# A change to a kernel

A Trainium2 kernel in raw Bass. Each change is traced through the code before it is run; then its result is given, and at the end why.

## The inputs

From the reference program:

~~~python
D_MODEL = 2048
BATCH = 1
SEQ = 256
DEPTH = 1
DEC_BATCH = 1
DEC_SEQ = 64
PAST_LEN = 256
CHUNK = 64
M_HEADS = 8
M_DK = 128
M_DV = 128
F_BIAS = 3.0
A_HEADS = 8
A_KV = 2
A_DH = 128
I_HEADS = 8
I_DH = 64
TOPK_MAX = 256
Q_BLOCK = 128
N_MEM = 256
C_HEADS = 4
C_DH = 256
N_BRANCH = 3
BRANCH_W = 1024
D_FF = 5632
CONV_W = 3
ROPE_THETA = 500000.0
ROPE_FRAC = 4
EPS = 1e-6
NEG = -1e30
IN_SPLITS = (M_HEADS * M_DK, M_HEADS * M_DK, M_HEADS * M_DV, M_HEADS * M_DV, M_HEADS, M_HEADS,
             A_HEADS * A_DH, A_KV * A_DH, A_KV * A_DH, I_HEADS * I_DH, I_DH, I_HEADS,
             C_HEADS * C_DH, N_BRANCH * D_MODEL)
IN_WIDTH = sum(IN_SPLITS)
kernel_name = "hybrid_mlstm_dsa_memxattn_convffn_step"
_drawn_inputs = setup_inputs
def setup_inputs(seed: int = 0) -> dict:
    key = jax.random.key(seed)
    ks = jax.random.split(key, 28)
    f32 = jnp.float32
    def nrm(k, shape, scale=1.0):
        return jax.random.normal(k, shape, f32) * scale
    F2 = 2 * D_FF
    return {
        "x_prompt": nrm(ks[0], (BATCH, SEQ, D_MODEL)),
        "x_sample": nrm(ks[1], (DEC_BATCH, DEC_SEQ, D_MODEL)),
        "mem_prompt": nrm(ks[2], (BATCH, N_MEM, D_MODEL)),
        "cache_dsa_k": nrm(ks[3], (DEPTH, DEC_BATCH, PAST_LEN, A_KV, A_DH)),
        "cache_dsa_v": nrm(ks[4], (DEPTH, DEC_BATCH, PAST_LEN, A_KV, A_DH)),
        "cache_dsa_kidx": nrm(ks[5], (DEPTH, DEC_BATCH, PAST_LEN, I_DH)),
        "state_mlstm_C": nrm(ks[6], (DEPTH, DEC_BATCH, M_HEADS, M_DV, M_DK), M_DK ** -0.5),
        "state_mlstm_n": nrm(ks[7], (DEPTH, DEC_BATCH, M_HEADS, M_DK), M_DK ** -0.5),
        "state_mlstm_m": nrm(ks[8], (DEPTH, DEC_BATCH, M_HEADS)),
        "state_ffn_conv": nrm(ks[9], (DEPTH, DEC_BATCH, CONV_W - 1, F2)),
        "cache_mem_k": nrm(ks[10], (DEPTH, DEC_BATCH, N_MEM, C_HEADS, C_DH)),
        "cache_mem_v": nrm(ks[11], (DEPTH, DEC_BATCH, N_MEM, C_HEADS, C_DH)),
        "g_mix": 1.0 + nrm(ks[12], (DEPTH, D_MODEL), 0.05),
        "w_in": nrm(ks[13], (DEPTH, D_MODEL, IN_WIDTH), D_MODEL ** -0.5),
        "b_igate": nrm(ks[14], (DEPTH, M_HEADS), 0.1),
        "b_fgate": F_BIAS + nrm(ks[15], (DEPTH, M_HEADS), 0.5),
        "w_branch": nrm(ks[16], (DEPTH, N_BRANCH, BRANCH_W, D_MODEL), BRANCH_W ** -0.5),
        "w_out": nrm(ks[17], (DEPTH, D_MODEL, D_MODEL), D_MODEL ** -0.5),
        "g_mem": 1.0 + nrm(ks[18], (DEPTH, D_MODEL), 0.05),
        "w_mem_kv": nrm(ks[19], (DEPTH, D_MODEL, 2 * C_HEADS * C_DH), D_MODEL ** -0.5),
        "g_ffn": 1.0 + nrm(ks[20], (DEPTH, D_MODEL), 0.05),
        "w_up": nrm(ks[21], (DEPTH, D_MODEL, F2), D_MODEL ** -0.5),
        "conv_w": nrm(ks[22], (DEPTH, CONV_W, F2), CONV_W ** -0.5),
        "conv_b": nrm(ks[23], (DEPTH, F2), 0.02),
        "w_down": nrm(ks[24], (DEPTH, D_FF, D_MODEL), D_FF ** -0.5),
        "g_final": 1.0 + nrm(ks[25], (D_MODEL,), 0.05),
    }
def setup_inputs(seed=0):
    import zlib
    import numpy as np
    out = dict(_drawn_inputs(seed))
    spreads = {}
    factors = {'conv_b': 4.487}
    for name, (base, spread) in spreads.items():
        noise = np.random.default_rng([zlib.crc32(name.encode()), seed]).standard_normal(out[name].shape)
        drawn = base * np.exp(spread * noise) if base else spread * noise
        out[name] = __import__('jax').numpy.asarray(drawn.astype(out[name].dtype))
    for name, factor in factors.items():
        out[name] = (out[name] * factor).astype(out[name].dtype)
    return out
~~~

## The kernel

This version passes the check below. Parts that the changes do not touch are left out, as marked.

~~~python
from contextlib import ExitStack, contextmanager
import numpy as np
import concourse.bass as bass
from concourse import mybir
F32 = mybir.dt.float32
F32R = mybir.dt.float32r
ACT = mybir.ActivationFunctionType
ALU = mybir.AluOpType
AX = mybir.AxisListType
ds = bass.ds
P = 128
D = 2048
TP, TS = 256, 64
T = TP + TS
PAST = 256
SS = PAST + TS
CH = 64
NCH = T // CH
KT = D // P
MH, AH, IH, CHD = 8, 8, 8, 4
NMEM = 256
# ... lines 22 to 40 left out
UK = 8
LEAD = 2
U_C, T_C = 0, 0
# ... lines 44 to 52 left out
X_ROWS = (P, P, TS)
KEYS = P + TP
Y_BATCHES = ((0, 0), (0, 1), (1, 0), (1, 1), (2, 0), (2, 1), (0, 2), (0, 3), (1, 2), (1, 3))
X_0, X_2, X_4, X_E = 0, TP, KEYS, KEYS + CH
X_I = X_E
XW = X_I + CH
BRANCHES = (0, 2, 1)
KV_UNITS = [u for n in range(4) for u in (("k", 0, n), ("v", 0, 2 * n), ("k", 1, n), ("v", 0, 2 * n + 1))]
KV_UNITS += [("k", 2, n) for n in range(4)] + [("v", 1, n) for n in range(8)] + [("k", 3, n) for n in range(4)]
KV_LAST = {(kind, h): j for j, (kind, h, n) in enumerate(KV_UNITS)}
U_CQ, T_CQ = len(KV_UNITS), CHD
MEM_SUM, MEM_ROW, X_SUM, X_ROW = 12, 14, 19, 21
WARM = 24
# ... lines 66 to 71 stand in the diff
CW = C_ADM + KEYS
C_FIRST = 384
SWAP128 = [(n + 16) % 32 for n in range(32)]
SWAP64 = [(n + 8) % 16 if n < 16 else n for n in range(32)]
# ... lines 76 to 96 left out
class Steps:
    def __init__(self, eng, sem):
        self.eng, self.sem, self.n, self.base = eng, sem, 0, 0
    def did(self, ins):
        ins.then_inc(self.sem, 1)
        self.n += 1
    def settle(self):
        self.eng.wait_ge(self.sem, self.base + self.n)
# ... lines 105 to 112 left out
class Place:
# ... lines 114 to 121 left out
    def through(self, j):
        return self.lap * RING + (self.u + j + 1 + RING)
    def split(self, j):
        return self.lap * RING + (self.u + j + 1)
    def bank(self, t):
        return (self.t + t) % 2
    def bank_free(self, t):
        return self.pair + ((self.t + t) // 2 + 1)
    def bank_read(self, t):
        return self.pair + ((self.t + t) // 2 + 2)
# ... lines 132 to 134 left out
def layer(nc, a, o):
    with ExitStack() as ctx:
        BASE = (nc.sbuf_base + 63) // 64 * 64
        END = nc.sbuf_usable_end - BASE
        R_RING = 0
        R_XN = R_RING + 3 * RING * UK * P * 4
        R_BC = R_XN + 2 * KT * T * 4
        R_BA = R_BC + 2 * 8 * T * 4
        R_BB = R_BA + 2 * 8 * T * 4
        R_K = R_BB + 2 * 8 * T * 4
        R_S = R_K + CW * 4
        R_W = R_S + 4224
        def at(name, off, shape, dt=F32):
            size = int(np.prod(shape)) * 4
            assert off + size <= END, name
            return nc.alloc_sbuf_tensor_at(name, [P] + shape, dt, offset=BASE + off)
        class Region:
            def __init__(self, off, end):
                self.off, self.end = off, end
            def __call__(self, name, shape, dt=F32):
                t = at(name, self.off, shape, dt)
                self.off += (int(np.prod(shape)) * 4 + 31) // 32 * 32
                assert self.off <= self.end, (name, self.off, self.end)
                return t
# ... lines 159 to 174 left out
        WE = END
        wc = Region(R_W, WE)
        kf = wc("mem_k_features", [CHD, 2, NMEM])
        mv = wc("mem_v_tokens", [CHD, 2, 256])
        minv = wc("mem_inverse_rms", [NMEM])
        mnv = wc("mem_inverse_rms_cols", [2])
        warm = wc("sqrt_table", [2])
        pro = Region(wc.off, WE)
# ... lines 183 to 185 left out
        memT = at("memT", R_XN, [KT, NMEM])
        sums_at = Region(R_XN + KT * NMEM * 4, R_BC)
# ... lines 188 to 190 left out
        nvar = sums_at("norm_var", [3, 4])
        diag = sums_at("inverse_diagonal", [T])
        zeros = at("zeros", R_BC, [3, P], F32R)
        mboth = at("mem_hi_lo", R_BA, [2, KT, NMEM], F32R)
# ... lines 195 to 211 stand in the diff
        rb = Region(R_BB, R_K)
        iqT = rb("index_qT", [4, T + CH])
        ki2 = rb("index_kT", [T])
# ... lines 215 to 230 stand in the diff
        DEs = wa("decays_sample", [P])
        DEi = wa("decays_inter", [2, CH])
        kw = wa("k_weighted", [2, P])
        kws = wa("k_weighted_sample", [2, P])
# ... lines 235 to 241 left out
        top8 = wb("top8", [3, 8])
# ... lines 243 to 283 left out
        psum = [ctx.enter_context(nc.psum_tensor(f"bank{n}", [P, 512], F32)) for n in range(8)]
        G, M = psum[0:2], psum[2:8]
        y_banks = M[0:5] + G
        K_BANKS = ((M[4], M[5]), (M[2], M[3]), (M[0],), (M[4], M[5]))
        def sem(name):
            return ctx.enter_context(nc.semaphore(name))
        tables_in, cache_in, gains_in, ident_in, rows_in = (sem(n) for n in ("tables_in", "cache_in", "gains_in", "identity_in",
                                                                             "rows_in"))
        mem_in, x_in = [sem(f"mem_in{n}") for n in range(4)], [sem(f"x_in{n}") for n in range(4)]
        hi_first, lo_first = (sem(n + "_first") for n in ("w_hi", "w_lo"))
        raw_in = [sem(f"raw_in{n}") for n in range(RING)]
        w_hi, w_lo, w_used = sem("w_hi"), sem("w_lo"), sem("w_used")
        bank_read = [sem("bank_read0"), sem("bank_read1")]
        act_own, dve_own = sem("act_own"), sem("dve_own")
        sp_passed, pool_passed, dve_passed = (sem(n) for n in ("sp_passed", "pool_passed", "dve_passed"))
        mm_hi, mm_lo = (sem("mem_" + n) for n in ("hi", "lo"))
        t_ones, t_zero, t_sq, t_red, t_sum, t_tot, t_inv, t_dg, t_row, x_red, x_sum, p_own = (
            sem(n) for n in ("sqrt_ones", "zeros", "squares", "mem_square_parts", "mem_square_sums", "totals", "inverse_rms", "inverse_diagonal", "inverse_rows",
                             "x_square_parts", "x_square_sums", "pool_own"))
        sums, variances, roots = sem("sums"), sem("variances"), sem("roots")
        n_x, n_hi, n_lo = sem("norm_x"), sem("norm_hi"), sem("norm_lo")
        c_pad, a_pad = sem("c_q_padding"), sem("a_padding")
        t_minv = sem("mem_inverse_row_read")
# ... lines 307 to 312 stand in the diff
            sem("b_" + n) for n in ("v_transposed", "gates_transposed", "v_tokens", "if_rows",
                                    "index_w", "swapped", "roped", "k_out", "v_out"))
        i_lg, i_relu, i_acc, i_key = (sem("i_" + n) for n in ("logits", "relu", "score", "sample_keys"))
        g_0, g_f8, g_l, g_a, g_X, g_xo, g_mo = (sem("g_" + n) for n in ("zeros", "f_rows", "ln", "ig_minus_b", "rows",
                                                                         "rows_out", "m_out"))
        a_dm, a_De, a_s0, a_vn, a_sd, a_tok, a_s1, a_dn, a_hn, a_hT, a_co, a_cn, a_ga, a_hi, a_lo, a_out = (
            sem("a_" + n) for n in ("masked", "decays", "scores", "v_tokens", "decayed", "values", "states", "denominators",
                                    "h_tokens", "h_turned", "C_prompt", "C_sample", "gated", "hi", "lo", "C_out"))
        g_e = sem("g_exp_minus_m")
        a_de, a_ds = [sem(f"a_rows_in{e}") for e in range(2)], sem("a_pair_in")
        a_tri = sem("a_pair_mask")
        r_own, q_sw, q_rope, q_sc, q_nm, q_exp, q_pn, q_pt, q_pT, q_pv, q_hi, q_lo = (
            sem("q_" + n) for n in ("rotating", "swapped", "roped", "scores", "negmax", "exp", "probs",
                                    "transposes", "pT", "values", "hi", "lo"))
        m_sum, m_hi, m_lo = (sem("m_" + n) for n in ("sum", "hi", "lo"))
        f_us, f_ext, f_c0, f_conv, f_th, f_y, f_hi, f_lo, f_rms = (
            sem("f_" + n) for n in ("state", "ext", "tap2", "conv", "tanh", "y", "hi", "lo", "rms"))
        h_sq, h_sum, h_hi, h_lo, h_g, h_last = (sem("h_" + n) for n in ("square", "square_sum", "hi", "lo", "scaled", "last_tile"))
        y_T, y_act, y_dve, y_out, u_out = (
            sem(n) for n in ("y_transposed", "y_tokens_act", "y_tokens_dve", "y_out", "u_out"))
# ... lines 333 to 344 left out
        def kv_stored(eng):
            eng.wait_ge(c_ko, 16 * CHD)
            eng.wait_ge(c_vo, 16 * CHD)
        block = ctx.enter_context(nc.Block())
        @block.sync
        def _(sp):
            def mem_chunk(n):
                sp.dma_start(memT[:, 4 * n:4 * n + 4, :].rearrange("p k t -> p (k t)"),
                             a["memT"][:, n * 4 * NMEM:(n + 1) * 4 * NMEM]).then_inc(mem_in[n], 16)
# ... lines 354 to 364 left out
            def load(pl, j, src, n=UK):
                sp.wait_ge(w_lo, pl.free(j))
                sp.sem_inc(sp_passed, 1)
# ... lines 368 to 433 left out
        def _(pe):
            pe.sem_inc(w_used, RING)
            pe.sem_inc(c_pv, 2)
            def multiply(pl, t, units, n, m=P, parts=None, each=None, c0=0, between=None):
                b = pl.bank(t)
                pe.wait_ge(bank_read[b], pl.bank_free(t))
                out = G[b][0:m, c0:n]
                for un, (j, hi, lo, k0, nk) in enumerate(units):
# ... lines 442 to 445 left out
                    pe.wait_ge(w_lo, pl.through(j))
# ... lines 447 to 454 left out
                    last.then_inc(w_used, 1)
            def tile_x(pl, t, j, each=None, c0=0):
                multiply(pl, t, [(j, xhi, xlo, 0, UK), (j + 1, xhi, xlo, UK, UK)], T, each=each, c0=c0)
            def k_unit(pl, head, j, un):
                h, l = v_units(whi, pl.slot(j)), v_units(wlo, pl.slot(j))
                for k in range(4):
                    k_ = 4 * un + k
                    if j == 0 and k == 2:
                        pe.wait_ge(w_lo, pl.through(0))
# ... lines 464 to 477 left out
                last.then_inc(w_used, 1)
            def v_unit(pl, j, un):
                h, l = (w[:, pl.slot(j), :, :].rearrange("p (k four) c -> p k (four c)", four=4) for w in (whi, wlo))
                pe.wait_ge(w_hi, pl.split(j))
                for k in range(2):
                    k_ = 2 * un + k
                    for m in range(2):
                        tok = slice(m * P, m * P + P)
                        pe.matmul(G[m][:, :], mhi[:, k_, tok], h[:, k, :], start=k_ == 0, stop=False)
                        pe.matmul(G[m][:, :], mlo[:, k_, tok], h[:, k, :], start=False, stop=False)
                    if k == 0:
                        pe.wait_ge(w_lo, pl.through(j))
                    for m in range(2):
                        last = pe.matmul(G[m][:, :], mhi[:, k_, m * P:m * P + P], l[:, k, :], start=False, stop=k_ == KT - 1)
                last.then_inc(w_used, 1)
            def turn(out, in_):
                return pe.transpose(out, in_, ident[0:in_.shape[0], 0:in_.shape[0]])
            def mm(out, lhsT, rhs, first=True, last=True):
                return pe.matmul(out, lhsT, rhs, start=first, stop=last)
            def square_sums(n, starts):
                pe.wait_ge(ident_in, 16)
                pe.wait_ge(x_sum if n else t_sum, 1)
                for u, t in enumerate(starts):
                    last = mm(M[n][:, u:u + 1], sq_sum[:, n, t:t + P], K[:, C_ONE:C_ONE + 1])
                last.then_inc(t_tot, 1)
            def inverse_rows(n, width):
# ... lines 504 to 519 stand in the diff
                for m in range(2):
                    b = M[5] if m == 0 else M[0]
                    for t in range(2):
                        turn(b[:, t * P:t * P + P], c_p[:, t, m * P:m * P + P])
# ... lines 524 to 540 stand in the diff
            pe.wait_ge(t_zero, 1)
            for n in range(WARM):
                pe.matmul(M[5][:, 0:NMEM], zeros[:, 0, :], zeros[:, 1:3, :].rearrange("p k c -> p (k c)"), start=True, stop=True)
            for j, (kind, h, un) in enumerate(KV_UNITS):
                if j == MEM_SUM:
                    square_sums(0, (0, P))
                if j == MEM_ROW:
                    inverse_rows(0, NMEM)
# ... lines 549 to 552 left out
                if kind == "v" and un == 0:
                    for m in range(2):
                        pe.wait_ge(bank_read[m], plc.bank_free(2 * h + m))
                if kind == "k" and h == 2 and un == 0:
                    pe.wait_ge(t_minv, 1)
                if kind == "k" and h == 3 and un == 0:
                    pe.wait_ge(c_kf, 1)
                if kind == "k":
                    pe.wait_ge(*((w_lo, plc.through(j)) if j else (lo_first, 1)))
# ... lines 562 to 569 left out
            for t in range(9):
# ... lines 571 to 573 left out
                if t == 4:
                    pe.wait_ge(c_lo, 2 * CHD + 2)
# ... lines 576 to 587 left out
                if t >= 5:
# ... lines 589 to 592 left out
                    for e in range(2):
                        q = 64 * e
                        mm(M[3 + e][:, 0:P], iqT[q:q + 64, n, 0:P], ki2[q:q + 64, 0:P])
                        mm(M[3 + e][:, P:KEYS], iqT[q:q + 64, n, P:TP], ki2[q:q + 64, 0:TP]).then_inc(i_lg, 1)
# ... lines 597 to 599 left out
                    for e in range(2):
                        q, b = 64 * e, M[(5, 0)[e]]
                        mm(b[:, 0:SS], iqT[q:q + 64, n, TP:TP + P], kis[q:q + 64, :]).then_inc(i_lg, 1)
            def head(i, e):
                return place(U_A + 8 * e, T_A + 4 * e, i, 16, 8)
            def a_scores(pl, i, e):
# ... lines 606 to 608 left out
                pe.wait_ge(bank_read[pl.bank(1)], pl.bank_read(1))
                pe.wait_ge(bank_read[pl.bank(2)], pl.bank_read(2))
# ... lines 611 to 765 left out
            for g in range(GROUPS):
# ... lines 767 to 772 left out
                for part in range(2):
                    for e in range(2):
                        b = pl.bank(e)
                        if part == 0:
                            pe.wait_ge(bank_read[b], pl.bank_free(e))
# ... lines 778 to 780 left out
                        pe.wait_ge(w_lo, pl.through(j))
# ... lines 782 to 788 left out
                        last.then_inc(w_used, 1)
# ... lines 790 to 794 left out
            def y_turns(n0, n1):
                for n in range(n0, n1):
# ... lines 797 to 800 left out
                    elif n >= 5:
                        pe.wait_ge(bank_read[n - 5], pl.bank_read((n - 5 - pl.bank(0)) % 2))
# ... lines 803 to 816 left out
        def _(act):
            act.dma_start(gcols[:, :, :].rearrange("p g k -> p (g k)"), a["gain_cols"]).then_inc(gains_in, 16)
            act.sem_inc(f_us, 1)
            act.sem_inc(bank_read[0], 1)
            act.sem_inc(bank_read[1], 1)
            def split(pl, *units):
                for j in units:
                    j += LEAD
                    act.wait_ge(raw_in[pl.slot(j)], pl.loads(j))
                    act.wait_ge(w_used, pl.free(j))
                    act.copy(whi[:, pl.slot(j), :, :], raw[:, pl.slot(j), :, :]).then_inc(w_hi, 1)
            def read_tile(pl, t, j, out, m=P, n=T, func=ACT.Copy, scale=1.0, bias=None):
                act.wait_ge(w_used, pl.through(j))
                kw_ = {} if bias is None else {"bias": bias}
                b = pl.bank(t)
                act.activation(out, G[b][0:m, 0:n], func, scale=scale, **kw_).then_inc(bank_read[b], 1)
# ... lines 833 to 848 left out
            def x_hi(q):
                act.wait_ge(n_x, q + 1)
                act.copy(xhi[:, 2 * q:2 * q + 2, :], xsc[:, q % 2, :, :]).then_inc(n_hi, 1)
# ... lines 852 to 855 left out
            for n in range(2):
                act.copy(whi[:, pl.slot(0), 4 * n:4 * n + 4, :], raw[:, pl.slot(0), 4 * n:4 * n + 4, :])\
# ... lines 858 to 867 left out
            def c_exps(h):
                act.wait_ge(c_nm, h + 1)
                for u in range(2):
                    act.activation(c_p[:, u, :], M[1][:, u * NMEM:(u + 1) * NMEM], ACT.Exp, scale=1.0 / 16,
                                   bias=c_st[:, 1, u:u + 1], accum_out=c_st[:, 2, u:u + 1])
                act.activation(c_p[:, 2, :], M[2][:, 0:NMEM], ACT.Exp, scale=1.0 / 16,
# ... lines 874 to 880 stand in the diff
                    act.copy(bhi[2][:, h * 2 + d, :], M[3 + d][:, 0:T]).then_inc(c_hi, 1)
            def v_tokens(p):
                act.wait_ge(t_inv, 1)
                act.wait_ge(w_used, pl.through(KV_LAST["v", p]))
                for m in range(2):
                    act.activation(mv[:, 2 * p:2 * p + 2, m, :], G[m][:, :].rearrange("p (h c) -> p h c", h=2), ACT.Identity,
                                   scale=mnv[:, m:m + 1]).then_inc(bank_read[m], 1)
                for m in range(2):
                    act.wait_ge(bank_read[m], pl.bank_read(2 * p + m))
                act.sem_inc(c_mvn, 2)
# ... lines 891 to 900 left out
            for j in range(U_CQ):
                split(pl, j)
                for f in after.get(j, ()):
                    f()
# ... lines 905 to 914 stand in the diff
            act.wait_ge(rows_in, 48)
            def relus(n):
                for e in range(2):
                    act.wait_ge(i_lg, 4 * n + e + 1)
# ... lines 919 to 921 left out
                for e in range(2):
# ... lines 923 to 925 left out
                    act.activation(rls[0:TS, e, :], M[(5, 0)[e]][0:TS, 0:SS], ACT.Relu, scale=0.125).then_inc(i_relu, 1)
            pl = place(U_B, T_B)
            for t in range(9):
                split(pl, 2 * t, 2 * t + 1)
                b = pl.bank(t)
                if 1 <= t < 7:
                    act.wait_ge(w_used, pl.through(2 * t + 1))
                if 1 <= t < 5:
                    act.copy(iqT[:, t - 1, CH:T], G[b][:, CH:T]).then_inc(bank_read[b], 1)
                elif 5 <= t < 7:
                    act.copy(kTp[:, t - 5, :], G[b][:, 0:TP])
                    act.copy(kTs[:, t - 5, PAST:SS], G[b][:, TP:T]).then_inc(bank_read[b], 1)
# ... lines 938 to 968 left out
            def a_tokens(h):
                act.wait_ge(a_s0, h + 1)
                n = 3 if h % 2 else 2
                act.copy(vt[:, 0:n, 0:P], M[1][:, 0:n * P].rearrange("p (s v) -> p s v", s=n)).then_inc(a_vn, 1)
            def a_states(h, stored):
# ... lines 974 to 976 left out
                act.copy(co[:, 0, 0:P + 1], M[3][:, 0:P + 1]).then_inc(a_co, 1)
# ... lines 978 to 989 left out
            def read_head(pl, i, t, e, n, func=ACT.Copy, scale=1.0):
                act.wait_ge(w_used, pl.through(2 * t + 1))
                b = pl.bank(t)
                act.activation(a_prompt(e, n), G[b][:, 0:TP], func, scale=scale)
                act.activation(a_sample(i, n)[:, e * CH:e * CH + CH], G[b][:, TP:T], func, scale=scale).then_inc(bank_read[b], 1)
            def a_head(i, h, e, lo, stored):
                pl = head(i, e)
                for t in range(4):
                    split(pl, 2 * t, 2 * t + 1)
                    if t == 0:
                        if h is not None:
                            a_exps(h, 1 - e)
                        if lo is not None:
                            act.wait_ge(a_lo, lo)
# ... lines 1004 to 1006 left out
                        else:
# ... lines 1008 to 1011 left out
                            act.copy(vns[0:TS, :], M[1][0:TS, 0:256]).then_inc(b_v, 1)
# ... lines 1013 to 1187 left out
        def _(dve):
# ... lines 1189 to 1201 left out
            def read_tile(pl, t, j, out, m=P, n=T):
                dve.wait_ge(w_used, pl.through(j))
                b = pl.bank(t)
                dve.tensor_copy(out, G[b][0:m, 0:n]).then_inc(bank_read[b], 1)
            def lo_part(out, x, hi, done):
                dve.tensor_tensor(out, x, f32(hi), ALU.subtract).then_inc(done, 1)
# ... lines 1208 to 1222 left out
            def square_part(n):
# ... lines 1224 to 1227 left out
                dve.tensor_tensor(sq_part[:, n, 0:NMEM], x[:, 0:NMEM], x[:, NMEM:512], ALU.add).then_inc(t_red, 1)
            def square_sum():
# ... lines 1230 to 1232 left out
                dve.tensor_tensor(sq_sum[:, 0, 0:NMEM], sq_part[:, 0, 0:NMEM], sq_part[:, 1, 0:NMEM], ALU.add).then_inc(t_sum, 1)
# ... lines 1234 to 1248 left out
            def inverse_row(n, out, width):
# ... lines 1250 to 1252 left out
                if n == 0:
                    dve.sem_inc(t_minv, 1)
            def k_features(h):
                dve.wait_ge(w_used, pl.through(KV_LAST["k", h]))
                if len(K_BANKS[h]) == 1:
                    for e in range(2):
                        last = dve.tensor_tensor(kf[:, h, e, :], K_BANKS[h][0][:, e * NMEM:e * NMEM + NMEM], minv[:, :], ALU.mult)
                    last.then_inc(c_kf, 1)
# ... lines 1261 to 1270 left out
                last.then_inc(c_kf, 1)
            def x_scaled(q):
                if q >= 2:
                    dve.wait_ge(n_lo, q - 1)
# ... lines 1275 to 1283 left out
            for n in range(2):
                dve.wait_ge(w_hi if n else hi_first, 1)
                u = slice(4 * n, 4 * n + 4)
# ... lines 1287 to 1292 left out
            def c_softmax(h):
                dve.wait_ge(c_sc, h + 1)
                dve.tensor_reduce(c_st[:, 0, 0:2], M[1][:, :].rearrange("p (u m) -> p u m", u=2), AX.X, ALU.max)
                own.did(dve.tensor_reduce(c_st[:, 0, 2:3], M[2][:, 0:NMEM], AX.X, ALU.max))
# ... lines 1297 to 1299 left out
                own.did(dve.reciprocal(c_st[:, 3, 0:3], c_st[:, 2, 0:3]))
                own.settle()
                for u in range(3):
                    last = dve.tensor_scalar(c_p[:, u, :], c_p[:, u, :], c_st[:, 3, u:u + 1], None, ALU.mult)
# ... lines 1304 to 1310 stand in the diff
                    lo_part(blo[2][:, h * 2 + d, :], M[3 + d][:, 0:T], bhi[2][:, h * 2 + d, :], c_lo)
            after = {0: (lambda: square_part(0),), 1: (lambda: mem_los(2), lambda: mem_los(3)), 2: (lambda: square_part(1),),
                     4: (lambda: mem_los(4), lambda: mem_los(5)), 6: (lambda: square_part(2),),
                     8: (lambda: mem_los(6), lambda: mem_los(7)), 9: (lambda: square_part(3), square_sum),
                     12: (lambda: inverse_columns(0, (P, P)),), 14: (lambda: inverse_row(0, minv, NMEM),),
                     15: (lambda: k_features(0),), 16: (lambda: k_features(1),),
                     19: (lambda: inverse_columns(1, (P, P, TS)),), 20: (lambda: k_features(2),),
# ... lines 1318 to 1321 left out
            for j in range(U_CQ):
                split(pl, j)
                for f in after.get(j, ()):
                    f()
# ... lines 1326 to 1335 stand in the diff
            dve.wait_ge(rows_in, 48)
            def m_rows():
                dve.wait_ge(g_l, 1)
                dve.wait_ge(g_0, 1)
# ... lines 1340 to 1344 left out
            parts = ((0, X_0, 0, TP), (1, X_0 + CH, CH, TP), (0, X_2, P, TP), (1, X_2 + CH, P + CH, TP), (0, X_4, TP, T))
# ... lines 1346 to 1350 left out
            def a_rows():
                for half, x, t0, t1 in parts:
                    last = dve.tensor_tensor(arow[0:MH, t0:t0 + CH], g_i[0:MH, t0:t0 + CH], xr[0:MH, half, x:x + CH],
                                             ALU.subtract)
                own.did(last)
                dve.sem_inc(dve_passed, 1)
# ... lines 1357 to 1360 left out
                dve.sem_inc(g_a, 1)
# ... lines 1362 to 1371 left out
            def accs(n):
# ... lines 1373 to 1383 left out
                for e in range(2):
# ... lines 1385 to 1387 left out
                    if h == 0:
                        dve.tensor_scalar(score[2], rls[0:TS, e, :], w, None, ALU.mult).then_inc(i_acc, 1)
# ... lines 1390 to 1393 left out
            def swap(n, out, in_, mask):
                if n >= 2:
                    dve.wait_ge(b_rp, n - 1)
                for dst, src in zip(out, in_):
                    last = dve.stream_shuffle(dst, src, mask)
                last.then_inc(b_sw, 1)
            pl = place(U_B, T_B)
            for t in range(9):
                split(pl, 2 * t, 2 * t + 1)
                b = pl.bank(t)
                if t == 0:
                    dve.wait_ge(w_used, pl.through(1))
                    own.did(dve.tensor_copy(ifw[0:32, :], G[b][0:32, 0:T]))
                    dve.tensor_copy(ki2[64:P, :], G[b][64:P, 0:T])
                    own.did(dve.tensor_copy(ki2[0:64, :], G[b][64:P, 0:T]))
                    own.settle()
                    dve.sem_inc(bank_read[b], 1)
                    dve.sem_inc(b_if, 1)
                    dve.stream_shuffle(fsh[0:32, :], ifw[0:32, :], SHIFT8).then_inc(g_f8, 1)
                    swap(0, [rt[:, 0, :]], [ki2[:, :]], SWAP64)
                for name, h in C_SLOTS.get(2 * CHD + t, ()):
                    stages[name](h)
                if 2 <= t < 6:
                    n = t - 2
                    dve.wait_ge(bank_read[pl.bank(n + 1)], pl.bank_read(n + 1))
                    swap(n + 1, [rt[:, (n + 1) % 2, CH:T]], [iqT[:, n, CH:T]], SWAP64)
                if t == 2:
                    m_rows()
                if t == 3:
# ... lines 1423 to 1425 left out
                if t == 5:
# ... lines 1427 to 1429 left out
                    own.did(dve.tensor_scalar(iw[0:TS, 2, :], M[2][0:TS, 80:88], IH ** -0.5, None, ALU.mult))
                    own.settle()
                    dve.sem_inc(b_iw, 1)
# ... lines 1433 to 1440 left out
                if 6 <= t < 8:
                    j = t - 6
                    r = rt[0:32, (j + 5) % 2, :]
                    dve.wait_ge(bank_read[pl.bank(j + 5)], pl.bank_read(j + 5))
# ... lines 1445 to 1449 left out
            def select(*us):
# ... lines 1451 to 1453 left out
                dve.sem_inc(dve_passed, 1)
# ... lines 1455 to 1514 left out
            def a_head(pl, i, h, e, rounds, stored):
                before = None if isinstance(h, int) and h == 0 else h - 1
                for t in range(4):
# ... lines 1518 to 1520 left out
                    if t == 1:
                        dve.wait_ge(w_used, pl.through(3))
# ... lines 1523 to 1575 left out
            def q_los(i):
                dve.wait_ge(q_hi, i + 1)
                lo, hi = blo[1][:, 2 * i:2 * i + 2, :], f32(bhi[1][:, 2 * i:2 * i + 2, :])
# ... lines 1579 to 1603 left out
            def merge_tiles(i, stages):
                pl = place(U_G, T_G, i, 36, 24)
                for n in range(4):
# ... lines 1607 to 1611 left out
                    for m, b in enumerate(BRANCHES):
# ... lines 1613 to 1619 left out
                        bank = pl.bank(t)
# ... lines 1621 to 1744 left out
            dve.wait_ge(w_used, pl.through(3))
            b = pl.bank(1)
            for u in range(3):
                t = slice(u * P, u * P + X_ROWS[u])
                dve.tensor_tensor(hT[:, KT - 1, t], hT[:, KT - 1, t], G[b][:, t], ALU.add).then_inc(h_last, 1)
            dve.wait_ge(h_last, 3)
            dve.sem_inc(bank_read[b], 1)
# ... lines 1752 to 1754 left out
            dve.sem_inc(f_rms, 2)
            for n in range(1, len(Y_BATCHES), 2):
# ... lines 1757 to 1762 left out
                if n == 1:
                    dve.tensor_copy(fnv[TS:P, 2, 2:3], fnv[0:TS, 2, 2:3]).then_inc(f_rms, 1)
        @block.gpsimd
        def _(pool):
            def wait(s_, value):
                pool.wait_ge(s_, value)
                pool.sem_inc(pool_passed, 1)
            def k_load(h):
                if h:
                    pool.wait_ge(c_sc, h)
                pool.dma_start(ckT[:, :, :].rearrange("p d m -> p (d m)"), a["cache_mem_kT"][h]).then_inc(c_ck, 16)
            def v_load(h):
                if h:
                    pool.wait_ge(c_pv, 2 * h + 2)
                pool.dma_start(cv[:, :, :].rearrange("p m c -> p (m c)"), a["cache_mem_v"][h]).then_inc(c_cv, 16)
            def k_store(h):
                pool.wait_ge(c_kf, h + 1)
                pool.dma_start(o["p_mem_k"][h], kf[:, h, :, :].rearrange("p d m -> p (d m)")).then_inc(c_ko, 16)
            def v_store(h):
                pool.wait_ge(c_mvn, h + 1)
                pool.dma_start(o["p_mem_v"][h], mv[:, h, :, :].rearrange("p m c -> p (m c)")).then_inc(c_vo, 16)
            def x_square_part(c):
# ... lines 1785 to 1795 left out
                else:
                    pool.sem_inc(p_own, 1)
                if c < 3:
                    pool.wait_ge(p_own, 2 * c + 2)
            for c in range(4):
                x_square_part(c)
            k_store(0)
            v_store(0)
# ... lines 1804 to 1810 stand in the diff
            pool.dma_start(kTs[:, :, 0:PAST], a["cache_dsa_kT"]).then_inc(cache_in, 16)
            for h in range(2, CHD):
                k_store(h)
                v_store(h)
            plc = place(U_C, T_C)
            pool.wait_ge(c_mvn, CHD)
            pool.wait_ge(c_kf, CHD)
            for n in range(2):
                pool.dma_start(kis[64 * n:64 * n + 64, 0:PAST], a["cache_dsa_kidxT"]).then_inc(cache_in, 16)
# ... lines 1820 to 1825 stand in the diff
            pool.memset(iqT[:, :, 0:CH], 0.0).then_inc(g_0, 1)
            pool.wait_ge(tables_in, 16)
            cos64, sin64 = K[:, C_COS64:C_COS64 + T], K[:, C_SIN64:C_SIN64 + T]
            cos128, sin128 = K[0:32, C_COS128:C_COS128 + T], K[0:32, C_SIN128:C_SIN128 + T]
            def rope(n, swapped, parts, cos, sin, done):
                own = 2 * n + 2
                pool.tensor_tensor(swapped, swapped, sin, ALU.mult).then_inc(r_own, 1)
                for x, lo, hi in parts:
                    last = pool.tensor_tensor(x, x, cos[:, lo:hi], ALU.mult)
                last.then_inc(r_own, 1)
                pool.wait_ge(r_own, own)
                for x, lo, hi in parts:
                    last = pool.tensor_tensor(x, x, swapped[:, lo:hi], ALU.add)
                last.then_inc(done, 1)
            pool.wait_ge(b_sw, 1)
            rope(0, rt[:, 0, :], [(ki2[:, :], 0, T)], cos64, sin64, b_rp)
            pool.wait_ge(b_rp, 1)
            pool.tensor_copy(kis[:, PAST:SS], ki2[:, TP:T]).then_inc(i_key, 1)
# ... lines 1844 to 1861 left out
            def pair_load(h):
                for e in range(2):
                    r = slice(e * CH, e * CH + CH)
                    pool.dma_start(DEs[r, r], gates[ds(h + e, 1), 0, X_4:X_E].broadcast_to([CH, CH])).then_inc(a_ds, 16)
                    pool.dma_start(DEi[:, e, :], gates[ds(h + e, 1), 0, X_I:XW].broadcast_to([P, CH])).then_inc(a_ds, 16)
# ... lines 1867 to 1877 left out
            pool.wait_ge(c_lo, 2 * CHD + 2)
# ... lines 1879 to 1896 left out
            pool.dma_start(o["s_k"], kTs[:, :, PAST:SS]).then_inc(b_kio, 16)
            pool.dma_start(o["kidx"], ki2[0:64, :]).then_inc(b_kio, 16)
# ... lines 1899 to 1983 left out
~~~

## The check

Each version is built for the chip and then run in the instruction-level simulator with its race detector on. The run must end, and the outputs must be finite and agree with the reference within bounds. A version can fail by a data race, a semaphore race, a deadlock, NaN or inf, wrong values, a read of memory that it has not written, or a refusal by the build. The simulator fills memory that was never written with NaN and refuses most reads of bytes that still belong to an earlier tile.

## Change 1, to the kernel above

~~~diff
--- before.py
+++ after.py
@@ -66,6 +66,7 @@
 C_SLOTS = {2: (("scores", 0),), 3: (("probs", 0),), 4: (("values", 0), ("scores", 1)), 5: (("probs", 1),),
            6: (("values", 1), ("scores", 2)), 7: (("probs", 2),), 8: (("values", 2), ("scores", 3)), 9: (("probs", 3),),
            10: (("values", 3),)}
+C_V_SPLITS = {2: 0, 3: 1, 5: 2, 7: 3}
 C_ID, C_ONE, C_TRI = 0, 128, 256
 C_COS128, C_SIN128, C_COS64, C_SIN64 = (384 + n * T for n in range(4))
 C_ADM = 384 + 4 * T
@@ -195,17 +196,20 @@
         mhi, mlo = mboth[:, 0, :, :], mboth[:, 1, :, :]
         ckT = wc("cache_mem_kT", [2, NMEM])
         cv = wc("cache_mem_v_head", [2, 256])
-        cq_all = wc("c_q_features", [2, 2, T + CH])
-        cq = cq_all[:, :, :, 0:T]
+        cqhi = wc("c_q_hi", [2, 2, TP], F32R)
+        cqs = wc("c_q_sample", [2, 2, P])
         c_st = wc("c_stats", [4, 4])
         R_WB = R_W + 29632
         assert wc.off <= R_WB
         wb = Region(R_WB, WE)
+        kTs = wb("kT_sample", [2, SS])
+        cvB = wb("cache_v", [2, 256])
+        mvs = Region(wb.off, WE)
+        mvhi, mvlo = (mvs("mem_v_" + n, [2, 2, 256], F32R) for n in ("hi", "lo"))
+        cqlo = mvs("c_q_lo", [2, 2, TP], F32R)
         kTp = wb("kT_prompt", [2, TP])
-        kTs = wb("kT_sample", [2, SS])
         vnp = wb("v_prompt", [2, 256])
         vns = wb("v_new", [256])
-        cvB = wb("cache_v", [2, 256])
         iw = wb("index_weights", [3, IH])
         acol = wb("ig_minus_b_cols", [3, MH])
         msk = wb("mask_bias", [KEYS + SS])
@@ -215,16 +219,20 @@
         kis = rb("index_kT_sample", [SS])
         c_p = at("c_probs", rb.off, [3, NMEM])
         rlp = rb("relu_prompt", [2, KEYS])
-        c_pT = at("c_probsT", rb.off, [2, T])
+        c_pThi = at("c_probsT_hi", rb.off, [2, TP], F32R)
+        c_pTs = at("c_probsT_sample", rb.off + 2 * TP * 4, [2, TS])
         rls = rb("relu_sample", [2, SS])
         xr = rb("gate_rows", [2, XW])
         ra = Region(R_BA, R_BB)
+        kfhi, kflo = (at("mem_k_" + n, R_BA + i * CHD * 2 * NMEM * 4, [CHD, 2, NMEM], F32R) for i, n in enumerate(("hi", "lo")))
         vraw = ra("vT_raw", [2, T])
         ifw = ra("if_iw_raw", [T])
         fsh = ra("f_shifted", [T])
         rt = ra("rope_swapped", [2, T])
         g_i, g_f, g_1, lf = (ra(n, [T]) for n in ("gate_i", "gate_f", "gate_tmp", "log_f"))
         mrow, arow, zrow = ra("m_rows", [T + CH]), ra("ig_minus_b", [T + CH]), ra("zeros", [T])
+        assert ra.off <= R_BB - 2 * TP * 4
+        c_pTlo = at("c_probsT_lo", R_BB - 2 * TP * 4, [2, TP], F32R)
         wa = Region(R_W, R_WB)
         a_all = wa("a_features", [2, 4 * TP + 4 * P])
         DE = wa("decays", [2, KEYS])
@@ -307,6 +315,7 @@
         hT_in, hT_rest = sem("hT_in"), sem("hT_rest")
         c_kf, c_ck, c_cv, c_mvn, c_ko, c_vo = (sem("c_" + n) for n in (
             "k_features", "cache_k", "cache_v", "v_tokens", "k_out", "v_out"))
+        c_kh, c_kl, c_vh, c_vl, c_qh, c_ql = (sem("c_" + n) for n in ("k_hi", "k_lo", "v_hi", "v_lo", "q_hi", "q_lo"))
         c_sc, c_nm, c_exp, c_pn, c_pt, c_pTa, c_pTd, c_pv, c_hi, c_lo = (sem("c_" + n) for n in (
             "scores", "negmax", "exp", "probs", "transposes", "pT_act", "pT_dve", "values", "hi", "lo"))
         b_vx, b_gx, b_v, b_if, b_iw, b_sw, b_rp, b_kio, b_vo = (
@@ -504,16 +513,18 @@
                 pe.wait_ge(t_dg, n + 1)
                 mm(M[n][:, 0:width], K[:, C_ONE:C_ONE + P], diag[:, 0:width]).then_inc(t_row, 1)
             def c_scores(h):
-                pe.wait_ge(c_kf, CHD)
+                pe.wait_ge(c_kl, h + 1)
                 pe.wait_ge(c_ck, h * 16 + 16)
-                for n in (T_CQ + 2 * h, T_CQ + 2 * h + 1):
-                    pe.wait_ge(bank_read[plc.bank(n)], plc.bank_read(n))
+                pe.wait_ge(c_ql, 2 * h + 2)
                 for t in range(2):
+                    tok, out = slice(t * P, t * P + P), M[1][:, t * NMEM:(t + 1) * NMEM]
                     for d in range(2):
-                        mm(M[1][:, t * NMEM:(t + 1) * NMEM], cq[:, h % 2, d, t * P:t * P + P], kf[:, h, d, :], d == 0, d == 1)
+                        mm(out, cqhi[:, h % 2, d, tok], kfhi[:, h, d, :], d == 0, False)
+                        mm(out, cqhi[:, h % 2, d, tok], kflo[:, h, d, :], False, False)
+                        mm(out, cqlo[:, h % 2, d, tok], kfhi[:, h, d, :], False, d == 1)
                 pe.wait_ge(c_pad, 1)
                 for d in range(2):
-                    last = mm(M[2][:, 0:NMEM], cq_all[:, h % 2, d, TP:TP + P], ckT[:, d, :], d == 0, d == 1)
+                    last = mm(M[2][:, 0:NMEM], cqs[:, h % 2, d, :], ckT[:, d, :], d == 0, d == 1)
                 last.then_inc(c_sc, 1)
             def c_probsT(h):
                 pe.wait_ge(c_pn, h + 1)
@@ -524,17 +535,20 @@
                     last = turn(b[:, TP:TP + P], c_p[:, 2, m * P:m * P + P])
                 last.then_inc(c_pt, 1)
             def c_values(h):
-                pe.wait_ge(c_pTa, h + 1)
-                pe.wait_ge(c_pTd, h + 1)
-                pe.wait_ge(c_mvn, h + 1)
+                pe.wait_ge(c_pTa, 3 * h + 3)
+                pe.wait_ge(c_pTd, 2 * h + 2)
+                pe.wait_ge(c_vl, h + 1)
                 pe.wait_ge(c_cv, h * 16 + 16)
                 pe.wait_ge(c_lo, h * 2 + 2)
                 for d in range(2):
                     b = M[3 + d]
+                    c = slice(d * P, d * P + P)
                     for m in range(2):
-                        mm(b[:, 0:TP], mv[:, h, m, d * P:d * P + P], c_pT[:, m, 0:TP], m == 0, m == 1)
+                        mm(b[:, 0:TP], mvhi[:, h % 2, m, c], c_pThi[:, m, :], m == 0, False)
+                        mm(b[:, 0:TP], mvhi[:, h % 2, m, c], c_pTlo[:, m, :], False, False)
+                        mm(b[:, 0:TP], mvlo[:, h % 2, m, c], c_pThi[:, m, :], False, m == 1)
                     for m in range(2):
-                        last = mm(b[:, TP:T], cv[:, m, d * P:d * P + P], c_pT[:, m, TP:T], m == 0, m == 1)
+                        last = mm(b[:, TP:T], cv[:, m, c], c_pTs[:, m, :], m == 0, m == 1)
                     last.then_inc(c_pv, 1)
             plc = place(U_C, T_C)
             stages = {"scores": c_scores, "probs": c_probsT, "values": c_values}
@@ -874,7 +888,25 @@
                                bias=c_st[:, 1, 2:3], accum_out=c_st[:, 2, 2:3]).then_inc(c_exp, 1)
             def c_pT0(h):
                 act.wait_ge(c_pt, h + 1)
-                act.copy(c_pT[:, 0, :], M[5][:, 0:T]).then_inc(c_pTa, 1)
+                act.copy(c_pThi[:, 1, :], M[0][:, 0:TP]).then_inc(c_pTa, 1)
+                act.copy(c_pThi[:, 0, :], M[5][:, 0:TP]).then_inc(c_pTa, 1)
+                act.copy(c_pTs[:, 0, :], M[5][:, TP:T]).then_inc(c_pTa, 1)
+            def c_k_hi(h):
+                act.wait_ge(c_kf, h + 1)
+                act.wait_ge(w_used, pl.through(U_CQ - 1))
+                act.copy(kfhi[:, h, :, :], kf[:, h, :, :]).then_inc(c_kh, 1)
+            def c_v_hi(h):
+                act.wait_ge(c_mvn, h + 1)
+                act.wait_ge(n_lo, UK)
+                if h >= 2:
+                    act.wait_ge(c_pv, 2 * h - 2)
+                act.copy(mvhi[:, h % 2, :, :], mv[:, h, :, :]).then_inc(c_vh, 1)
+            def c_q_hi(n):
+                h, d = n // 2, n % 2
+                if h >= 2:
+                    act.wait_ge(c_sc, h - 1)
+                act.wait_ge(w_used, pl.through(U_CQ + 2 * n + 1))
+                act.copy(cqhi[:, h % 2, d, :], G[pl.bank(T_CQ + n)][:, 0:TP]).then_inc(c_qh, 1)
             def c_his(h):
                 for d in range(2):
                     act.wait_ge(c_pv, h * 2 + (d + 3))
@@ -905,10 +937,11 @@
             for n in range(2 * CHD):
                 h = n // 2
                 split(pl, U_CQ + 2 * n, U_CQ + 2 * n + 1)
-                if n % 2 == 0:
-                    if h >= 2:
-                        act.wait_ge(c_sc, h - 1)
-                    read_tile(pl, T_CQ + n, U_CQ + 2 * n + 1, cq[:, h % 2, 0, :])
+                if n < CHD:
+                    c_k_hi(n)
+                if n in C_V_SPLITS:
+                    c_v_hi(C_V_SPLITS[n])
+                c_q_hi(n)
                 for name, h in C_SLOTS.get(n, ()):
                     stages[name](h)
             act.wait_ge(tables_in, 16)
@@ -1304,7 +1337,26 @@
                 last.then_inc(c_pn, 1)
             def c_pT1(h):
                 dve.wait_ge(c_pt, h + 1)
-                dve.tensor_copy(c_pT[:, 1, :], M[0][:, 0:T]).then_inc(c_pTd, 1)
+                dve.wait_ge(c_pTa, 3 * h + 1)
+                lo_part(c_pTlo[:, 1, :], M[0][:, 0:TP], c_pThi[:, 1, :], c_pTd)
+                dve.tensor_copy(c_pTs[:, 1, :], M[0][:, TP:T])
+                dve.wait_ge(c_pTa, 3 * h + 3)
+                lo_part(c_pTlo[:, 0, :], M[5][:, 0:TP], c_pThi[:, 0, :], c_pTd)
+            def c_k_lo(h):
+                dve.wait_ge(c_kh, h + 1)
+                lo_part(kflo[:, h, :, :], kf[:, h, :, :], kfhi[:, h, :, :], c_kl)
+            def c_v_lo(h):
+                dve.wait_ge(c_vh, h + 1)
+                lo_part(mvlo[:, h % 2, :, :], mv[:, h, :, :], mvhi[:, h % 2, :, :], c_vl)
+            def c_q_lo(n):
+                h, d, b = n // 2, n % 2, pl.bank(T_CQ + n)
+                if h >= 2:
+                    dve.wait_ge(c_sc, h - 1)
+                dve.wait_ge(c_qh, n + 1)
+                dve.tensor_copy(cqs[:, h % 2, d, 0:TS], G[b][:, TP:T])
+                lo_part(cqlo[:, h % 2, d, :], G[b][:, 0:TP], cqhi[:, h % 2, d, :], c_ql)
+                dve.wait_ge(c_ql, n + 1)
+                dve.sem_inc(bank_read[b], 1)
             def c_los(h):
                 for d in range(2):
                     dve.wait_ge(c_hi, h * 2 + (d + 1))
@@ -1326,10 +1378,11 @@
             for n in range(2 * CHD):
                 h = n // 2
                 split(pl, U_CQ + 2 * n, U_CQ + 2 * n + 1)
-                if n % 2:
-                    if h >= 2:
-                        dve.wait_ge(c_sc, h - 1)
-                    read_tile(pl, T_CQ + n, U_CQ + 2 * n + 1, cq[:, h % 2, 1, :])
+                if n < CHD:
+                    c_k_lo(n)
+                if n in C_V_SPLITS:
+                    c_v_lo(C_V_SPLITS[n])
+                c_q_lo(n)
                 for name, h in C_SLOTS.get(n, ()):
                     stages[name](h)
             dve.wait_ge(tables_in, 16)
@@ -1804,7 +1857,7 @@
             k_store(1)
             v_store(1)
             pool.wait_ge(n_lo, UK)
-            pool.memset(cq_all[:, :, :, T:T + CH], 0.0).then_inc(c_pad, 1)
+            pool.memset(cqs[:, :, :, TS:P], 0.0).then_inc(c_pad, 1)
             k_load(0)
             v_load(0)
             pool.dma_start(cvB[:, :, :], a["cache_dsa_v"][0, 0].rearrange("(u p) j d -> p u (j d)", p=P)).then_inc(cache_in, 16)
@@ -1820,6 +1873,7 @@
             for h in range(1, CHD):
                 k_load(h)
                 v_load(h)
+            pool.wait_ge(c_sc, CHD)
             pool.memset(zrow[0:MH, :], 0.0)
             pool.memset(xr[0:MH, :, :], 0.0)
             pool.memset(iqT[:, :, T:T + CH], 0.0)
~~~

### Trace

1. The hunks, in order.
- Adds `C_V_SPLITS = {2: 0, 3: 1, 5: 2, 7: 3}`.
- W region: `cq_all` becomes `cqhi` and `cqs`. `kTs` and `cvB` move to the front of `wb`. `mvhi`, `mvlo` and `cqlo` overlay the rest.
- R_BB: `c_pT` splits into `c_pThi` and `c_pTs`. R_BA: `kfhi` and `kflo` overlay the `ra` tensors, and `c_pTlo` lies behind them.
- Six semaphores: `c_kh, c_kl, c_vh, c_vl, c_qh, c_ql`.
- PE: `c_scores` and `c_values` use three F32R products for the prompt, with changed waits.
- ACT: `c_pT0` makes three copies; `c_k_hi`, `c_v_hi` and `c_q_hi` are new, as are their slot calls.
- DVE: the matching low parts; `c_q_lo` frees the G bank.
- Pool: the memset goes to the `cqs` padding, and `wait_ge(c_sc, CHD)` stands before the `zrow` memset.

2. W space. `wc` holds kf 8192, mv 8192, minv 1024, two padded 32s, ckT 2048, cv 2048, cqhi 4096, cqs 2048 and c_st 64. The sum is 27776, under 29632. `wb` needs 4608 + 4096·3 = 16896 bytes. The value of END and RING are not printed, so the outer limit cannot be formed.

3. R_BB. iqT is 6144, ki2 1280 and kis 1280, so `c_p` starts at 8704 and ends at 11776. `c_pThi` is 11776..13824 and `c_pTs` 13824..14336. The old `c_pT` filled the same 2560 bytes, so nothing new is aliased.

4. R_BA. `kfhi` is 0..8192 and `kflo` 8192..16384, each with 2048 bytes per head. `c_pTlo` is 18432..20480. The `ra` tensors: vraw 0..2560, ifw 2560..3840, fsh 3840..5120, rt 5120..7680, four gate rows to 12800, mrow to 14336, arow to 15872, zrow to 17152. The assert against 18432 holds. `mboth` lies under all this; `c_k_hi` waits `w_used` for `U_CQ - 1`, after the last KV matmul, so that overlay is ordered.

5. Does `c_v_hi` wait long enough? `c_pv` is seeded with 2, and values(0) brings it to 4. For h=2 the wait is `2 * h - 2` = 2, met by the seed alone. The buffer `mvhi[:, 0]` is read by values(0). ACT runs `c_v_hi(2)` in slot 5, though, after `c_his(0)` in slot 4, which waits for 3 and then 4. For h=3, slot 7 follows `c_his(1)` with its wait for 6. Program order on ACT supplies what the constant lacks, and the DVE low part follows through `c_vh`.

6. Q tiles. Slot 0: ACT copies `G[b]` to `cqhi`, then `c_qh` is 1; DVE waits `n + 1` = 1, so the two never read the bank together. DVE copies `cqs`, writes `cqlo`, waits `c_ql` 1 and then increments `bank_read`. At n=4, h=2, both wait `c_sc` 1 before reusing buffer 0. At n=7, both wait `c_sc` 2 and `c_ql` ends at 8, the number scores(3) asks for. The padding of `cqs` is covered by `c_pad`.

7. Probability banks. ACT reads M[0], giving `c_pTa` 3h+1, then M[5] twice, up to 3h+3. DVE reads M[0] after 3h+1 and M[5] after 3h+3. ACT has left each bank by then, so no collision arises. The totals 3h+3 and 2h+2 match the waits in `c_values`. `c_pThi` is rewritten after `c_pt` h+1, behind values(h-1) on PE, whose matmuls complete in program order.

8. Removed waits. `c_scores` no longer waits `c_kf` 4. M[2] held head 1's key features; DVE drains it in its `after` list at unit 16, before its slot loop, and `c_kl` 1 comes from slot 0. That bank is safe. The old `bank_read` waits are replaced by `c_ql`.

9. Who overwrites `kfhi` and `kflo` before the last scores have read them? scores(3) belongs to slot 8, which is B tile t=0. `kfhi[3]` is 6144..8192 and `kflo[3]` 14336..16384. Pool's `zrow` at 15872 overlaps the latter, and the new `c_sc` wait closes that one.

10. DVE at t=0 in B: `dve.wait_ge(w_used, pl.through(1))`, then ifw (head 1 bytes), fsh (heads 1 and 2), then `swap(0, [rt[:, 0, :]], ...)`. `rt[:, 0, :]` spans 5120..6400. Bytes 6144..6400 are `kfhi[:, 3, 0, 0:64]`, on all 128 partitions. Heads 1 and 2 were read in slots 4 and 6, ahead of B's tile on PE, so only head 3 is open.

11. Does anything hold the shuffle until scores(3) is done? `swap` waits `b_rp` only for n >= 2. The DVE wait on `c_sc` 4 is in `c_softmax(3)`, called by `stages[name](h)` after this block. `c_q_lo(7)` waited `c_sc` 2. `rows_in` 48 stands before B; its DMAs are not on the printed Pool stretch and their gates are not shown. The `w_used` wait covers PE work up to the second unit of B tile 0.

12. On PE, the order of tile and stages inside slot 8 is left out. ACT and DVE both take the tile first and the stages second from the same table. If PE does likewise, scores(3) comes after the increment DVE waited for, behind values(2). PE's reads of `kfhi[3]` and DVE's write into it are then unordered. If PE ran its stages first, `w_used` would close this place.

13. Later writers. `rt[:, 1, :]` is written at t=2, and `mrow`/`arow` in `m_rows` or later, all behind the softmax's wait for `c_sc` 4. Pool's `rope(0)` on `rt[:, 0, :]` follows the `c_sc` 4 wait. `c_pTlo` is clear of `ra`. `kTp` over `mvhi` is written at t=5, after `c_his(3)` at t=2. The writers of `msk` are left out.

14. Is the Pool wait a deadlock? scores(3) needs `c_ql` 8, `c_kl` 4 and `c_ck` 64. Pool issues `k_load(3)` ahead of its wait. B units 0 and 1 were split in C slot 7 through `LEAD`, so `c_sc` 4 is reachable.

15. Weighing: the semaphore counts, the bank handovers and the visible space hold. The one exposed access is the DVE shuffle into `rt[:, 0, :]` over `kfhi[3]`, ahead of any printed `c_sc` 4 wait on DVE. With the tile-first order that the other engines show, the forecast is a data race between this write and PE's scores(3). The hidden PE order is the main doubt.

Verdict before the run: it fails with a data race (chance of passing: 27 in 100).

### Result

The version failed with a data race.

~~~text
RaceCondition: Single-core race (core 0)
WRITE(rope_swapped_113) without proper synchronization with prior op READ(mem_k_hi_108) which is PE instruction #1054, but this WRITE is only synchronized with PE instructions through #1035.
Prior Instruction I-2705 :  PE Matmult out=[dt.float32@bank3_set:[[512, 128], [1, 256]]] in=[dt.float32r@mem_k_hi_108_set+1536:[[2048, 128], [1, 256]], dt.float32r@c_q_lo_92_set+512:[[1024, 128], [1, 128]]] start_tensor_calc=False stop_tensor_calc=False tile_size=(128, 128) tile_position=(0, 0) 
Current Instruction I-13624 : DVE StreamShuffle out=[dt.float32@rope_swapped_113_set:[[640, 128], [1, 320]]] in=[dt.float32@index_kT_100_set:[[320, 128], [1, 320]]] mask=(8, 9, 10, 11, 12, 13, 14, 15, 0, 1, 2, 3, 4, 5, 6, 7, 16, 17, 18, 19, 20, 21, 22, 23, 24, 25, 26, 27, 28, 29, 30, 31)  update:S[b_swapped]++1
~~~

## Trying a fix

Steps 10 to 12 found this. The WRITE is `swap(0, [rt[:, 0, :]], ...)`, bytes 5120..6400. PE #1054 is scores(3) reading `mem_k_hi` from element 1536, byte 6144, and DVE is ordered only through PE #1035. A repair needs `c_sc` 4 before the t=0 rotary shuffle; put before `b_if`, it also orders followers of that signal.

~~~diff
--- before.py
+++ after.py
@@ -1462,4 +1462,5 @@
                     own.settle()
                     dve.sem_inc(bank_read[b], 1)
+                    dve.wait_ge(c_sc, CHD)
                     dve.sem_inc(b_if, 1)
                     dve.stream_shuffle(fsh[0:32, :], ifw[0:32, :], SHIFT8).then_inc(g_f8, 1)
~~~

The wait puts the shuffle behind every score matmul. scores(3) and values(2) before it need only DVE work of the C slots, and `bank_read` is released ahead of the wait, so a cycle is unlikely. The count 4 is final. The remaining risk is a left-out writer of `g_i`, `mrow` or `msk` that starts too early on another queue, or a left-out PE wait on `b_if` before scores(3). A pass is more likely than not. Chance of passing: 77 in 100.

The patched version passed the check.

The pass bears out the cause: `c_sc` 4 now comes before the t=0 swap, which cures the fault in the simulator; the patched version was not run on a chip. The wait also holds back `b_if` and the `fsh` shuffle. `fsh`, at 3840..5120, shares no byte with head 3, so that early start is given up. Whether followers of `b_if` needed the order rests on left-out lines.

## Why change 1 failed

The rule is in the architecture page of the Trainium skill: engines run independently unless a semaphore orders them. Before the change, the scores read `kf` in the W region, so no score operand lay under the `ra` tensors, and DVE's early swap was harmless. A chip could give wrong head 3 scores if DVE got ahead. No chip run shows it.

The trace in hindsight. The forecast was right. Steps 10 and 11 decided it, and both hold. Recounted and holding: 27776 bytes in `wc`, `c_p` at 8704, `zrow` at 15872, the `c_pv` seed of 2 that meets the wait for head 2, and `c_ck` 64 for scores(3). Step 12 rested on left-out PE lines and leaned to tile first; the result bears that out, since the read lies beyond what DVE's wait covered. Step 5 takes `c_his` to be the ACT "values" stage, whose table is left out. Step 13 leaves the writers of `msk` open, and it does not name `g_i`, whose first 512 bytes, 7680..8192, also lie over `kfhi[3]` and whose writers are left out; the pass of the patched version shows no race at either place in the simulator.

To carry over. When new operands are overlaid on scratch of a later phase, list every writer of those bytes on every engine and find what orders it after the last reader, directly or through other engines. A wait added on one engine (here Pool before `zrow`) does not order another engine's earlier write.
